# A change to a kernel

A Trainium2 kernel in raw Bass for eight cores. Each change is traced through the code before it is run; then its result is given, and at the end why.

## The reference

~~~python
import jax, jax.numpy as jnp
from jax import lax
import numpy as np
D_MODEL = 1024
BATCH = 32
SEQ = 2048
DEPTH = 2
HEAD_DIM = 64
N_Q_HEADS = 16
N_KV_HEADS = 4
GQA_GROUP = N_Q_HEADS // N_KV_HEADS
ATTN_WIDTH = N_Q_HEADS * HEAD_DIM
KV_WIDTH = N_KV_HEADS * HEAD_DIM
WINDOW = 128
BLOCK = WINDOW
CONV_WIDTH = D_MODEL
CONV_K = 3
D_FF = 4 * D_MODEL
RMS_EPS = 1e-6
NEG_INF = -1e30
IN_SPLIT_SIZES = (ATTN_WIDTH, KV_WIDTH, KV_WIDTH, CONV_WIDTH, CONV_WIDTH, CONV_WIDTH, D_MODEL, D_MODEL)
IN_COLS = sum(IN_SPLIT_SIZES)
kernel_name = "hybrid_swa_sink_alibi_shortconv_gated_block"
def rmsnorm(x, g):
    xf = x.astype(jnp.float32)
    y = xf * lax.rsqrt(jnp.mean(xf * xf, axis=-1, keepdims=True) + RMS_EPS)
    return (y * g.astype(jnp.float32)).astype(x.dtype)
def alibi_slopes():
    h = np.arange(1, N_Q_HEADS + 1, dtype=np.float32)
    return jnp.asarray(np.power(np.float32(2.0), -8.0 * h / N_Q_HEADS), dtype=jnp.float32)
def sliding_window_sink_attention(q, k, v, sinks):
    B, S = q.shape[0], q.shape[1]
    nblk = S // BLOCK
    qb = q.reshape(B, nblk, BLOCK, N_KV_HEADS, GQA_GROUP, HEAD_DIM)
    kb = k.reshape(B, nblk, BLOCK, N_KV_HEADS, HEAD_DIM)
    vb = v.reshape(B, nblk, BLOCK, N_KV_HEADS, HEAD_DIM)
    pad = ((0, 0), (1, 0), (0, 0), (0, 0), (0, 0))
    k_band = jnp.concatenate([jnp.pad(kb[:, :-1], pad), kb], axis=2)
    v_band = jnp.concatenate([jnp.pad(vb[:, :-1], pad), vb], axis=2)
    qb = jnp.moveaxis(qb, 1, 0)
    k_band = jnp.moveaxis(k_band, 1, 0)
    v_band = jnp.moveaxis(v_band, 1, 0)
    r = jnp.arange(BLOCK)[:, None]
    j = jnp.arange(2 * BLOCK)[None, :]
    dist = BLOCK + r - j
    in_window = (dist >= 0) & (dist < WINDOW)
    slopes = alibi_slopes().reshape(N_KV_HEADS, GQA_GROUP)
    bias = -slopes[:, :, None, None] * dist.astype(jnp.float32)[None, None]
    sink = sinks.astype(jnp.float32).reshape(1, N_KV_HEADS, GQA_GROUP, 1, 1)
    scale = HEAD_DIM ** -0.5
    def one_block(args):
        qi, ki, vi, i = args
        s = jnp.einsum('bqhgd,bkhd->bhgqk', qi, ki, preferred_element_type=jnp.float32) * scale + bias
        valid = in_window & ((i - 1) * BLOCK + j >= 0)
        s = jnp.where(valid, s, NEG_INF)
        m = jnp.maximum(jnp.max(s, axis=-1, keepdims=True), sink)
        p = jnp.exp(s - m)
        denom = jnp.sum(p, axis=-1, keepdims=True) + jnp.exp(sink - m)
        return jnp.einsum('bhgqk,bkhd->bqhgd', (p / denom).astype(vi.dtype), vi)
    out = lax.map(one_block, (qb, k_band, v_band, jnp.arange(nblk)))
    return jnp.moveaxis(out, 0, 1).reshape(B, S, ATTN_WIDTH)
def gated_short_conv(b_gate, c_gate, u, conv_w, conv_b):
    y = c_gate * u
    z = lax.conv_general_dilated(
        y, conv_w[:, None, :], window_strides=(1,), padding=[(CONV_K - 1, 0)],
        dimension_numbers=('NWC', 'WIO', 'NWC'), feature_group_count=CONV_WIDTH)
    return b_gate * (z + conv_b)
def setup_inputs(seed: int = 0) -> dict:
    key = jax.random.key(seed)
    ks = jax.random.split(key, 18)
    f32 = jnp.float32
    nrm = lambda k, shape, s: jax.random.normal(k, shape, f32) * s
    return {
        "x": nrm(ks[0], (BATCH, SEQ, D_MODEL), 1.0),
        "g_mix": 1.0 + nrm(ks[1], (DEPTH, D_MODEL), 0.02),
        "w_in": nrm(ks[2], (DEPTH, D_MODEL, IN_COLS), D_MODEL ** -0.5),
        "b_gates": nrm(ks[3], (DEPTH, 2 * D_MODEL), 0.02),
        "sinks": nrm(ks[4], (DEPTH, N_Q_HEADS), 1.0),
        "w_attn_out": nrm(ks[5], (DEPTH, ATTN_WIDTH, D_MODEL), ATTN_WIDTH ** -0.5),
        "conv_w": nrm(ks[6], (DEPTH, CONV_K, CONV_WIDTH), CONV_K ** -0.5),
        "conv_b": nrm(ks[7], (DEPTH, CONV_WIDTH), 0.02),
        "w_conv_out": nrm(ks[8], (DEPTH, CONV_WIDTH, D_MODEL), CONV_WIDTH ** -0.5),
        "w_o": nrm(ks[9], (DEPTH, D_MODEL, D_MODEL), D_MODEL ** -0.5),
        "g_mlp": 1.0 + nrm(ks[10], (DEPTH, D_MODEL), 0.02),
        "w_up": nrm(ks[11], (DEPTH, D_MODEL, D_FF), D_MODEL ** -0.5),
        "w_down": nrm(ks[12], (DEPTH, D_FF, D_MODEL), D_FF ** -0.5),
        "g_final": 1.0 + nrm(ks[13], (D_MODEL,), 0.02),
    }
def reference(x, g_mix, w_in, b_gates, sinks, w_attn_out, conv_w, conv_b, w_conv_out, w_o,
              g_mlp, w_up, w_down, g_final):
    B, S, _ = x.shape
    split_idx = list(np.cumsum(IN_SPLIT_SIZES)[:-1])
    for l in range(DEPTH):
        h = rmsnorm(x, g_mix[l])
        proj = jnp.einsum('bsd,dc->bsc', h, w_in[l])
        q, k, v, cb, cc, cu, ga, gc = jnp.split(proj, split_idx, axis=-1)
        q = q.reshape(B, S, N_Q_HEADS, HEAD_DIM)
        k = k.reshape(B, S, N_KV_HEADS, HEAD_DIM)
        v = v.reshape(B, S, N_KV_HEADS, HEAD_DIM)
        y_attn = jnp.einsum('bse,ed->bsd', sliding_window_sink_attention(q, k, v, sinks[l]), w_attn_out[l])
        y_conv = jnp.einsum('bse,ed->bsd', gated_short_conv(cb, cc, cu, conv_w[l], conv_b[l]), w_conv_out[l])
        gate_a = jax.nn.sigmoid(ga + b_gates[l, :D_MODEL])
        gate_c = jax.nn.sigmoid(gc + b_gates[l, D_MODEL:])
        merged = gate_a * y_attn + gate_c * y_conv
        x = x + jnp.einsum('bsd,de->bse', merged, w_o[l])
        h2 = rmsnorm(x, g_mlp[l])
        u = jnp.square(jax.nn.relu(jnp.einsum('bsd,df->bsf', h2, w_up[l])))
        x = x + jnp.einsum('bsf,fd->bsd', u, w_down[l])
    return rmsnorm(x, g_final)
~~~

## The kernel

This version passes the check below.

~~~python
import numpy as np
import ml_dtypes
import concourse.bass as bass
import concourse.mybir as mybir
from concourse.bass_utils import run_bass_kernel_spmd
F32 = mybir.dt.float32
BF16 = mybir.dt.bfloat16
AF = mybir.ActivationFunctionType
ALU = mybir.AluOpType
D = 1024
KC = 8
T = 512
NBLK = 4
L_FULL = 2
SEQ = 2048
N_CORES = 8
NQH = 16
HD = 64
EPS = 1e-6
NWSLOT = 5
NPSB = 8
SPASS = (1, 2, 0, 1, 2)
XP = 4
WP = 4
TDMA = 3
OQ, OK_, OV, OCB, OCC, OCU, OGA, OGC = 0, 1024, 1280, 1536, 2560, 3584, 4608, 5632
HE = [0, 1, 2, 3, 8, 9, 10, 11]
HO = [4, 5, 6, 7, 12, 13, 14, 15]
def _win_perm():
    cols = []
    for c in range(8):
        cols += list(range(OQ + HE[c] * 64, OQ + HE[c] * 64 + 64))
        cols += list(range(OQ + HO[c] * 64, OQ + HO[c] * 64 + 64))
    cols += list(range(OK_, OK_ + 256))
    cols += list(range(OV, OV + 256))
    for i in range(8):
        cols += list(range(OCC + 128 * i, OCC + 128 * i + 128))
        cols += list(range(OCU + 128 * i, OCU + 128 * i + 128))
        cols += list(range(OCB + 128 * i, OCB + 128 * i + 128))
        cols += list(range(OGC + 128 * i, OGC + 128 * i + 128))
    cols += list(range(OGA, OGA + 1024))
    return np.asarray(cols, dtype=np.int64)
MQ, MKV, MC, MGA = 0, 1024, 1536, 5632
def _tile_catalogue():
    t = [("win", 0, MQ, 512), ("win", 0, MQ + 512, 512), ("win", 0, MKV, 512)]
    t += [("win", 0, MC + 512 * i, 512) for i in range(8)]
    t += [("wco", 0, 512 * jg, 512) for jg in range(2)]
    for jg in range(2):
        t += [("win", 0, MGA + 512 * jg, 512), ("wao", 0, 512 * jg, 512)]
    t += [("wo", 0, 512 * og, 512) for og in range(2)]
    t += [("wup", 0, 512 * fg, 512) for fg in range(8)]
    t += [("wdn", 1024 * kq, 512 * og, 512) for og in range(2) for kq in range(4)]
    return t
T512 = _tile_catalogue()
TIDX = {k: i for i, k in enumerate(T512)}
class Prog:
    ENG = ["pe", "act", "dve", "pool", "sp"]
    def __init__(self):
        self.q = {e: [] for e in self.ENG}
        self.cnt = {}
        self.seen = {e: {} for e in self.ENG}
        self.lastw = {}
        self.readers = {}
    def op(self, eng, fn, reads=(), writes=(), inc=True, dma=None):
        deps = {}
        def add(t):
            if t is None:
                return
            s, v = t
            if v > deps.get(s, 0):
                deps[s] = v
        for r in reads:
            add(self.lastw.get(r))
        for w in writes:
            add(self.lastw.get(w))
            rd = self.readers.get(w)
            if rd:
                for s, v in rd.items():
                    add((s, v))
        waits = []
        seen = self.seen[eng]
        for s, v in deps.items():
            if s == "pe" and eng == "pe":
                continue
            if v > seen.get(s, 0):
                waits.append((s, v))
                seen[s] = v
        if dma is not None:
            self.cnt[dma] = self.cnt.get(dma, 0) + 16
            tok = (dma, self.cnt[dma])
            incspec = (dma, 16)
        elif inc:
            self.cnt[eng] = self.cnt.get(eng, 0) + 1
            tok = (eng, self.cnt[eng])
            incspec = (eng, 1)
        else:
            tok = (eng, self.cnt.get(eng, 0) + 1)
            incspec = None
        self.q[eng].append((waits, fn, incspec))
        for r in reads:
            rd = self.readers.setdefault(r, {})
            if tok[1] > rd.get(tok[0], 0):
                rd[tok[0]] = tok[1]
        for w in writes:
            self.lastw[w] = tok
            self.readers[w] = {}
        return tok
    def final_wait(self, eng, toks):
        waits = []
        for s, v in toks:
            if v > self.seen[eng].get(s, 0):
                waits.append((s, v))
                self.seen[eng][s] = v
        self.q[eng].append((waits, None, None))
    def sem_keys(self):
        return list(self.cnt.keys())
def build_program(ntiles, depth, tiles_per_seq=4, dbg=None):
    nc = bass.Bass("TRN2", target_bir_lowering=False)
    L = depth
    dt = nc.dram_tensor
    N512 = len(T512)
    x_d = dt("x", [ntiles, 128, KC * T], F32, kind="ExternalInput").ap()
    out_d = dt("out", [ntiles, 128, KC * T], F32, kind="ExternalOutput").ap()
    w512_d = dt("w512", [L, N512, 128, KC * 512], F32, kind="ExternalInput").ap()
    NPV = L * 64 + 8
    pvec_d = dt("pvec", [128, NPV], F32, kind="ExternalInput").ap()
    sink_d = dt("sinkb", [128, L * 16], F32, kind="ExternalInput").ap()
    etab_d = dt("etab", [128, 2 * 16 * 128], F32, kind="ExternalInput").ap()
    idb_d = dt("identb", [128, 128], BF16, kind="ExternalInput").ap()
    scr512 = dt("wscr512", [L, N512, 128, KC * 512], BF16, kind="Internal").ap()
    sb = nc.alloc_sbuf_tensor
    big = sb("big", [128, 32, T], BF16)
    xT = sb("xT", [128, 2, KC, T], F32)
    hb = sb("hb", [128, KC, T], BF16)
    mbuf = sb("mbuf", [128, KC, T], F32)
    kT = sb("kT", [128, L, 2, 5 * 128], BF16)
    Vt = sb("Vt", [128, L, 5, 4 * 65], BF16)
    etab = sb("etab_s", [128, 2, 16, 128], F32)
    PT = sb("PT", [128, 4, 1024], BF16)
    sexp = sb("sexp", [128, 4, T], F32)
    ccs = sb("ccs", [128, T], F32)
    yb = sb("yb", [128, 2, T + 2], F32)
    zb = sb("zb", [128, 2, T], F32)
    yh = sb("yh", [128, L, 8, 2], F32)
    attn_n = sb("attn_n", [128, 3, D], BF16)
    den = sb("den", [128, 2, 8], F32)
    rden = sb("rden", [128, 2, 8], F32)
    wk = sb("wk", [128, 5, T], F32)
    ssb = sb("ssb", [128, T], BF16)
    mse = sb("mse", [128, T], F32)
    rst = sb("rst", [128, 3, T], F32)
    wbuf = sb("wbuf", [128, NWSLOT, KC, 512], BF16)
    pvec = sb("pvec_s", [128, NPV], F32)
    hbias = sb("hbias", [128, L, 16], F32)
    sexpk = sb("sinkexp", [128, L * 16], F32)
    epsc = sb("epsc", [128, 1], F32)
    identb = sb("identb_s", [128, 128], BF16)
    ones = sb("ones", [128, 128], BF16)
    psf = nc.alloc_psum_tensor("psf", [128, NPSB, 512], F32)
    P = Prog()
    P.sbuf_left = nc.sbuf_bytes_remaining
    def col(name, l, c):
        base = {"g_mix": 0, "g_mlp": 8, "b_ga": 16, "b_gc": 24, "cw0": 32, "cw1": 40, "cw2": 48, "cb": 56}[name]
        o = l * 64 + base + c
        return pvec[:, o:o + 1]
    def gfin(c):
        o = L * 64 + c
        return pvec[:, o:o + 1]
    PV_, SK_, ET_, ID_, ON_, EP_, HBI_ = [("c", i) for i in range(7)]
    def emit_xload(t, pieces=XP, after=()):
        b = t % 2
        n = KC // pieces
        for p in range(pieces):
            P.op("sp", lambda e, t=t, b=b, p=p, n=n: e.dma_start(
                out=xT[:, b, p * n:(p + 1) * n, :].rearrange("q a n -> q (a n)"),
                in_=x_d[t, :, p * n * T:(p + 1) * n * T]),
                reads=after, writes=[("xT", b, p * n + i) for i in range(n)], dma=("xl", b, p))
    P.op("sp", lambda e: e.dma_start(out=pvec[:], in_=pvec_d), writes=[PV_], dma=("cst", 0))
    emit_xload(0, KC)
    X0 = [("xT", 0, KC - 1)]
    P.op("sp", lambda e: e.dma_start(out=sexpk[:], in_=sink_d), reads=X0, writes=[SK_], dma=("cst", 1))
    P.op("sp", lambda e: e.dma_start(out=identb[:], in_=idb_d), reads=X0, writes=[ID_], dma=("cst", 2))
    P.op("sp", lambda e: e.dma_start(out=etab[:].rearrange("p a h q -> p (a h q)"), in_=etab_d), reads=X0, writes=[ET_], dma=("cst", 3))
    P.q["sp"][-1][0].append((("w", 1), 16))
    P.op("dve", lambda e: e.memset(ones[:], 1.0), writes=[ON_])
    P.op("dve", lambda e: e.memset(epsc[:], EPS), writes=[EP_])
    P.op("dve", lambda e: e.memset(Vt[:], 1.0), writes=[("V", l, s) for l in range(L) for s in range(5)])
    for l in range(L):
        P.op("dve", lambda e, l=l: e.tensor_scalar(hbias[:, l, :], pvec[:, l * 64 + 16:l * 64 + 32], 0.5, None, ALU.mult),
             reads=[PV_], writes=[HBI_])
    wtiles = []
    sp_at = []
    cur = {"t": 0}
    def wget(kind, l, r0, c0, ncol):
        i = len(wtiles)
        slot = i % NWSLOT
        res = ("w", slot)
        rd = dict(P.readers.get(res, {}))
        wtiles.append(((kind, l, r0, c0, ncol), slot, rd, cur["t"]))
        fill = i // NWSLOT + 1
        P.lastw[res] = (res, 16 * fill)
        P.readers[res] = {}
        P.cnt[res] = 16 * fill
        if i == 0:
            for p in range(WP - 1):
                P.lastw[("wf", p)] = (("wf", p), 16)
                P.cnt[("wf", p)] = 16
        sp_at.append(len(P.q["sp"]))
        return slot
    def emit_weight_dmas():
        seen = P.seen["pool"]
        q = P.q["pool"]
        st_cnt = {}
        stored = {}
        stores = []
        def need(s, v, waits):
            if v > seen.get(s, 0):
                waits.append((s, v))
                seen[s] = v
        nth = {}
        for i, ((kind, l, r0, c0, ncol), slot, rd, t_) in enumerate(wtiles):
            idx = TIDX[(kind, r0, c0, ncol)]
            scr = scr512[l, idx]
            srcf = w512_d[l, idx]
            key = (l, idx)
            if key not in nth:
                nth[key] = len(nth)
            fill = i // NWSLOT + 1
            waits = []
            for s, v in rd.items():
                need(s, v, waits)
            if i in (1, 2):
                need(("xl", 0, KC // 2 * i - 1), 16, waits)
            if st_cnt.get(slot, 0):
                need(("ws", slot), st_cnt[slot], waits)
            dst = wbuf[:, slot, :, 0:ncol]
            if key in stored:
                need(stored[key][0], stored[key][1], waits)
                s_ = scr.rearrange("p (kc n) -> p kc n", kc=KC)
            else:
                s_ = srcf.rearrange("p (kc n) -> p kc n", kc=KC)
            np_ = WP if i == 0 else 1
            n_ = KC // np_
            for p in range(np_):
                q.append((waits if p == 0 else [], (lambda e, dst=dst, s_=s_, p=p, n_=n_: e.dma_start(
                    out=dst[:, p * n_:(p + 1) * n_, :], in_=s_[:, p * n_:(p + 1) * n_, :])),
                    (("w", slot) if p == np_ - 1 else ("wf", p), 16)))
            if key not in stored and t_ == (1 if nth[key] < 10 else SPASS[nth[key] % len(SPASS)]):
                st_cnt[slot] = st_cnt.get(slot, 0) + 16
                P.cnt[("ws", slot)] = st_cnt[slot]
                stored[key] = (("ws", slot), st_cnt[slot])
                d_ = scr.rearrange("p (kc n) -> p kc n", kc=KC)
                stores.append((sp_at[max(i - 1, 0)], ([(("w", slot), 16 * fill)], (lambda e, dst=dst, d_=d_: e.dma_start(
                    out=d_, in_=dst)), (("ws", slot), 16))))
        for at, item in reversed(stores):
            P.q["sp"].insert(at, item)
    psstate = {"n": 0, "ring": list(range(NPSB))}
    def psget():
        r = psstate["ring"]
        b = r[psstate["n"] % len(r)]
        psstate["n"] += 1
        return b
    rr = {}
    def ring(name, n):
        v = rr.get(name, 0)
        rr[name] = v + 1
        return v % n
    def mm(b, lhsT, rhs, start, stop, reads, inc):
        P.op("pe", lambda e: e.matmul(psf[:, b, :], lhsT, rhs, start=start, stop=stop),
             reads=reads, writes=[("ps", b)], inc=inc)
    def mm_group(b, slot, c0, src):
        for kc in range(KC):
            ap, res = src(kc)
            mm(b, wbuf[:, slot, kc, c0:c0 + 128], ap, kc == 0, kc == KC - 1, [("w", slot), res], kc == KC - 1)
    def mm_outer(bs, slot, src):
        for kc in range(KC):
            ap, res = src(kc)
            p = kc * WP // KC
            wres = ("wf", p) if len(wtiles) == 1 and p < WP - 1 else ("w", slot)
            for c, b in enumerate(bs):
                mm(b, wbuf[:, slot, kc, c * 128:(c + 1) * 128], ap, kc == 0, kc == KC - 1,
                   [wres, res], kc == KC - 1)
    def bigc(i):
        return big[:, i, :]
    H0, Q0, CV0, AT0 = 0, 8, 16, 24
    def s_hb(kc):
        return hb[:, kc, :], ("hb", kc)
    def s_h0(kc):
        return bigc(H0 + kc), ("big", H0 + kc)
    def s_cv(kc):
        return bigc(CV0 + kc), ("big", CV0 + kc)
    def s_at(kc):
        return bigc(AT0 + kc), ("big", AT0 + kc)
    def stat_chunk(xb, kc):
        acc = sexp[:, 0, :]
        if kc == 0:
            P.op("act", lambda e: e.activation(acc, xT[:, xb, kc, :], AF.Square),
                 reads=[("xT", xb, kc)], writes=[("sx", 0)])
            return
        s = 1 + ring("sq", 3)
        P.op("act", lambda e: e.activation(sexp[:, s, :], xT[:, xb, kc, :], AF.Square),
             reads=[("xT", xb, kc)], writes=[("sx", s)])
        if kc == KC - 1:
            P.op("dve", lambda e: e.tensor_tensor(ssb[:], acc, sexp[:, s, :], ALU.add),
                 reads=[("sx", 0), ("sx", s)], writes=[("ssb",)])
        else:
            P.op("dve", lambda e: e.tensor_tensor(acc, acc, sexp[:, s, :], ALU.add),
                 reads=[("sx", 0), ("sx", s)], writes=[("sx", 0)])
    def stat_mm():
        b = psget()
        mm(b, ones[:], ssb[:], True, True, [ON_, ("ssb",)], True)
        return b
    def stat_fin(b, r, power):
        P.op("act", lambda e: e.activation(mse[:], psf[:, b, :], AF.Ln, bias=epsc[:, 0:1], scale=1.0 / D),
             reads=[("ps", b), EP_], writes=[("mse",)])
        P.op("act", lambda e: e.activation(rst[:, r, :], mse[:], AF.Exp, scale=power),
             reads=[("mse",)], writes=[("rst", r)])
    R1, R2, RF = 0, 1, 2
    def norm_chunk(dst, dres, xb, kc, g, r):
        P.op("dve", lambda e: e.scalar_tensor_tensor(dst, xT[:, xb, kc, :], g, rst[:, r, :], ALU.mult, ALU.mult),
             reads=[("xT", xb, kc), ("rst", r), PV_], writes=[dres])
    def h_ahead(xb, kc):
        norm_chunk(hb[:, kc, :], ("hb", kc), xb, kc, col("g_mix", 0, kc), R1)
    def emit_final(t, pieces):
        xb = t % 2
        for kc in range(KC):
            norm_chunk(xT[:, xb, kc, :], ("xT", xb, kc), xb, kc, gfin(kc), RF)
            if (kc + 1) % (KC // pieces) == 0:
                n = KC // pieces
                k0 = kc + 1 - n
                P.op("sp", lambda e, k0=k0, n=n: e.dma_start(
                    out=out_d[t, :, k0 * T:(k0 + n) * T],
                    in_=xT[:, xb, k0:k0 + n, :].rearrange("q a n -> q (a n)")),
                    reads=[("xT", xb, k0 + i) for i in range(n)], dma=("xo", xb, kc))
    fin = []
    for kc in range(KC):
        P.op("dve", lambda e, kc=kc: e.tensor_scalar(hb[:, kc, :], xT[:, 0, kc, :], col("g_mix", 0, kc), None, ALU.mult),
             reads=[("xT", 0, kc), PV_], writes=[("hb", kc)])
        stat_chunk(0, kc)
    def emit_layer(t, l):
        xb = t % 2
        first = (t % tiles_per_seq == 0)
        last_of_seq = (t % tiles_per_seq == tiles_per_seq - 1)
        late = l > 0 or t == 0
        s_h = s_h0 if late else s_hb
        psstate["ring"] = list(range(NPSB))
        def q_evict(b, c):
            if not late:
                P.op("act", lambda e: e.activation(bigc(Q0 + c), psf[:, b, :], AF.Copy, scale=0.125),
                     reads=[("ps", b)], writes=[("big", Q0 + c)])
            else:
                P.op("dve", lambda e: e.scalar_tensor_tensor(bigc(Q0 + c), psf[:, b, :], 0.125, rst[:, R1, :], ALU.mult, ALU.mult),
                     reads=[("ps", b), ("rst", R1)], writes=[("big", Q0 + c)])
        def h_mix(kc):
            norm_chunk(bigc(H0 + kc), ("big", H0 + kc), xb, kc, col("g_mix", l, kc), R1)
        slot = wget("win", l, 0, MQ, 512)
        bs = [psget() for _ in range(4)]
        mm_outer(bs, slot, s_hb)
        if late:
            stat_fin(stat_mm(), R1, -0.5)
            h_mix(0)
            h_mix(1)
        for c in range(4):
            q_evict(bs[c], c)
        if late:
            for kc in range(2, KC):
                h_mix(kc)
        slot = wget("win", l, 0, MQ + 512, 512)
        for c in range(4):
            b = psget()
            mm_group(b, slot, c * 128, s_hb)
            if fin and c == 0:
                stat_fin(stat_mm(), RF, -0.5)
            q_evict(b, 4 + c)
        slot = wget("win", l, 0, MKV, 512)
        for cc_ in range(2):
            b = psget()
            mm_group(b, slot, cc_ * 128, s_hb)
            if late:
                P.op("dve", lambda e, b=b, cc_=cc_: e.tensor_tensor(kT[:, l, cc_, 128:640], psf[:, b, :], rst[:, R1, :], ALU.mult),
                     reads=[("ps", b), ("rst", R1)], writes=[("kT", l, 1 + s_) for s_ in range(4)])
            else:
                P.op("act", lambda e, b=b, cc_=cc_: e.activation(kT[:, l, cc_, 128:640], psf[:, b, :], AF.Copy),
                     reads=[("ps", b)], writes=[("kT", l, 1 + s_) for s_ in range(4)])
        for blk in range(NBLK):
            b = psget()
            for kc in range(KC):
                ap, res = s_h(kc)
                P.op("pe", lambda e, b=b, slot=slot, kc=kc, blk=blk, ap=ap: e.matmul(
                    psf[:, b, 0:256], ap[:, blk * 128:(blk + 1) * 128], wbuf[:, slot, kc, 256:512],
                    start=(kc == 0), stop=(kc == KC - 1)),
                    reads=[("w", slot), res], writes=[("ps", b)], inc=(kc == KC - 1))
            P.op("act", lambda e, b=b, blk=blk: e.activation(
                Vt[:, l, 1 + blk, :].rearrange("p (g d) -> p g d", g=4)[:, :, 0:64],
                psf[:, b, 0:256].rearrange("p (g d) -> p g d", g=4), AF.Copy),
                reads=[("ps", b)], writes=[("V", l, 1 + blk)])
        if fin:
            emit_final(fin.pop(0), XP)
        if t == 0 and l == 0:
            P.op("act", lambda e: e.activation(sexpk[:], sexpk[:], AF.Exp), reads=[SK_], writes=[SK_])
        emit_mix(t, l, s_h, first, last_of_seq)
        psstate["ring"] = list(range(NPSB))
        gq = []
        def ga(j, sg):
            bg = psget()
            mm_group(bg, sg, (j % 4) * 128, s_h)
            gs = ring("gate", 3)
            P.op("act", lambda e: e.activation(wk[:, gs, :], psf[:, bg, :], AF.Tanh, bias=hbias[:, l, j:j + 1], scale=0.5),
                 reads=[("ps", bg), HBI_], writes=[("wk", gs)])
            gq.append(gs)
        def ya(j, sw):
            by = psget()
            mm_group(by, sw, (j % 4) * 128, s_at)
            gs = gq.pop(0)
            ts = 3 + ring("tmpb", 2)
            P.op("dve", lambda e: e.scalar_tensor_tensor(wk[:, ts, :], wk[:, gs, :], 1.0, psf[:, by, :], ALU.add, ALU.mult),
                 reads=[("ps", by), ("wk", gs)], writes=[("wk", ts)])
            P.op("dve", lambda e: e.tensor_tensor(bigc(CV0 + j), wk[:, ts, :], mbuf[:, j, :], ALU.add),
                 reads=[("wk", ts), ("m", j)], writes=[("big", CV0 + j)])
        sgs, sws = {}, {}
        seq = [("g", 0), ("g", 1), ("g", 2)]
        for j in range(8):
            seq.append(("y", j))
            if j + 3 < 8:
                seq.append(("g", j + 3))
        for kind, j in seq:
            if kind == "g":
                if j // 4 not in sgs:
                    sgs[j // 4] = wget("win", l, 0, MGA + 512 * (j // 4), 512)
                ga(j, sgs[j // 4])
            else:
                if j // 4 not in sws:
                    sws[j // 4] = wget("wao", l, 0, 512 * (j // 4), 512)
                ya(j, sws[j // 4])
        def wo_evict(b, j):
            P.op("dve", lambda e: e.scalar_tensor_tensor(xT[:, xb, j, :], psf[:, b, :], 0.5, xT[:, xb, j, :], ALU.mult, ALU.add),
                 reads=[("ps", b), ("xT", xb, j)], writes=[("xT", xb, j)])
            P.op("act", lambda e: e.activation(hb[:, j, :], xT[:, xb, j, :], AF.Copy, scale=col("g_mlp", l, j)),
                 reads=[("xT", xb, j), PV_], writes=[("hb", j)])
        slot = wget("wo", l, 0, 0, 512)
        bs = [psget() for _ in range(4)]
        mm_outer(bs, slot, s_cv)
        for j in range(4):
            wo_evict(bs[j], j)
        slot = wget("wo", l, 0, 512, 512)
        for j in range(4, 8):
            b = psget()
            mm_group(b, slot, (j - 4) * 128, s_cv)
            wo_evict(b, j)
            stat_chunk(xb, j - 4)
        def up_evict(b, f):
            rs = ring("relu", 3)
            P.op("act", lambda e: e.activation(wk[:, rs, :], psf[:, b, :], AF.Relu),
                 reads=[("ps", b)], writes=[("wk", rs)])
            P.op("dve", lambda e: e.tensor_tensor(bigc(f), wk[:, rs, :], wk[:, rs, :], ALU.mult),
                 reads=[("wk", rs)], writes=[("big", f)])
        for fg in range(8):
            slot = wget("wup", l, 0, 512 * fg, 512)
            if fg == 0:
                bs = [psget() for _ in range(4)]
                mm_outer(bs, slot, s_hb)
                for ff in range(4):
                    up_evict(bs[ff], ff)
                continue
            for ff in range(4):
                b = psget()
                mm_group(b, slot, ff * 128, s_hb)
                up_evict(b, 4 * fg + ff)
                if fg == 1:
                    stat_chunk(xb, 4 + ff)
            if fg == 2:
                stat_fin(stat_mm(), R2, -1.0)
        ahead = l == L - 1 and t + 1 < ntiles
        if ahead:
            nxb = (t + 1) % 2
        for og in range(2):
            bs = [psget() for _ in range(4)]
            for kq in range(4):
                slot = wget("wdn", l, 1024 * kq, 512 * og, 512)
                for jj in range(4):
                    for kc in range(KC):
                        f = kq * 8 + kc
                        mm(bs[jj], wbuf[:, slot, kc, jj * 128:(jj + 1) * 128], bigc(f), f == 0, f == 31,
                           [("w", slot), ("big", f)], kc == KC - 1)
                if og == 0 and ahead:
                    if kq == 0:
                        for kc in range(KC):
                            stat_chunk(nxb, kc)
                    if kq == 1:
                        stat_fin(stat_mm(), R1, -0.5)
            if og == 0 and ahead:
                for kc in range(KC):
                    h_ahead(nxb, kc)
            for jj in range(4):
                j = 4 * og + jj
                ts = 3 + ring("tmpb", 2)
                P.op("dve", lambda e, b=bs[jj], ts=ts: e.tensor_tensor(wk[:, ts, :], psf[:, b, :], rst[:, R2, :], ALU.mult),
                     reads=[("ps", bs[jj]), ("rst", R2)], writes=[("wk", ts)])
                P.op("dve", lambda e, ts=ts, j=j: e.tensor_tensor(xT[:, xb, j, :], wk[:, ts, :], xT[:, xb, j, :], ALU.add),
                     reads=[("wk", ts), ("xT", xb, j)], writes=[("xT", xb, j)])
                if l + 1 < L:
                    P.op("act", lambda e, j=j: e.activation(hb[:, j, :], xT[:, xb, j, :], AF.Copy, scale=col("g_mix", l + 1, j)),
                         reads=[("xT", xb, j), PV_], writes=[("hb", j)])
            for j in range(4 * og, 4 * og + 4):
                stat_chunk(xb, j)
    def emit_mix(t, l, s_h, first, last_of_seq):
        psstate["ring"] = [4, 5, 6, 7]
        fill = []
        cv = {"prev": None}
        def emit_cb():
            slot_, i_, s_ = cv["prev"]
            bcb = psget()
            mm_group(bcb, slot_, 256, s_h)
            P.op("dve", lambda e: e.tensor_tensor(bigc(CV0 + i_), psf[:, bcb, :], zb[:, s_, :], ALU.mult),
                 reads=[("ps", bcb), ("z", s_)], writes=[("big", CV0 + i_)])
        cslot = {}
        def conv_c(i):
            cslot[i] = wget("win", l, 0, MC + 512 * i, 512)
            bcc = psget()
            mm_group(bcc, cslot[i], 0, s_h)
            P.op("act", lambda e: e.activation(ccs[:], psf[:, bcc, :], AF.Copy),
                 reads=[("ps", bcc)], writes=[("ccs",)])
        def conv_u(i):
            bcu = psget()
            mm_group(bcu, cslot[i], 128, s_h)
            s = ring("conv", 2)
            if first:
                P.op("dve", lambda e: e.memset(yb[:, s, 0:2], 0.0), writes=[("ybh", s)])
            else:
                P.op("dve", lambda e: e.tensor_copy(yb[:, s, 0:2], yh[:, l, i, :]),
                     reads=[("yh", l, i)], writes=[("ybh", s)])
            P.op("dve", lambda e: e.tensor_tensor(yb[:, s, 2:T + 2], psf[:, bcu, :], ccs[:], ALU.mult),
                 reads=[("ps", bcu), ("ccs",)], writes=[("yb", s)])
            P.op("act", lambda e: e.activation(zb[:, s, :], yb[:, s, 2:T + 2], AF.Identity, bias=col("cb", l, i), scale=col("cw2", l, i)),
                 reads=[("yb", s), PV_], writes=[("z", s)])
            P.op("dve", lambda e: e.scalar_tensor_tensor(zb[:, s, :], yb[:, s, 1:T + 1], col("cw1", l, i), zb[:, s, :], ALU.mult, ALU.add),
                 reads=[("yb", s), ("ybh", s), ("z", s)], writes=[("z", s)])
            P.op("dve", lambda e: e.scalar_tensor_tensor(zb[:, s, :], yb[:, s, 0:T], col("cw0", l, i), zb[:, s, :], ALU.mult, ALU.add),
                 reads=[("yb", s), ("ybh", s), ("z", s)], writes=[("z", s)])
            if not last_of_seq:
                P.op("dve", lambda e: e.tensor_copy(yh[:, l, i, :], yb[:, s, T:T + 2]),
                     reads=[("yb", s)], writes=[("yh", l, i)])
            cv["prev"] = (cslot[i], i, s)
        def gc(j):
            bg = psget()
            mm_group(bg, cslot[j], 384, s_h)
            P.op("act", lambda e: e.activation(mbuf[:, j, :], psf[:, bg, :], AF.Tanh, bias=hbias[:, l, 8 + j:9 + j], scale=0.5),
                 reads=[("ps", bg), HBI_], writes=[("m", j)])
        sws = {}
        def yc(j):
            if j // 4 not in sws:
                sws[j // 4] = wget("wco", l, 0, 512 * (j // 4), 512)
            by = psget()
            mm_group(by, sws[j // 4], (j % 4) * 128, s_cv)
            P.op("dve", lambda e: e.scalar_tensor_tensor(mbuf[:, j, :], mbuf[:, j, :], 1.0, psf[:, by, :], ALU.add, ALU.mult),
                 reads=[("ps", by), ("m", j)], writes=[("m", j)])
        for i in range(8):
            fill.append(lambda i=i: conv_c(i))
            if i > 0:
                fill.append(emit_cb)
            fill.append(lambda i=i: conv_u(i))
            if i < 6:
                fill.append(lambda i=i: gc(i))
        fill.append(emit_cb)
        fill.append(lambda: gc(6))
        fill.append(lambda: gc(7))
        for j in range(8):
            fill.append(lambda j=j: yc(j))
        def F(n):
            for _ in range(n):
                if fill:
                    fill.pop(0)()
        def emit_scores(blk, gp, st):
            kbs = [1] if (first and blk == 0) else [0, 1]
            for kb in kbs:
                slot_k = blk + kb
                for p in range(2):
                    b = 2 * kb + p
                    P.op("pe", lambda e, p=p, b=b, slot_k=slot_k: e.matmul(
                        psf[:, b, :].rearrange("p (a q) -> p a q", a=4),
                        kT[p * 64:(p + 1) * 64, l, gp, slot_k * 128:(slot_k + 1) * 128],
                        big[p * 64:(p + 1) * 64, Q0 + 4 * gp:Q0 + 4 * gp + 4, blk * 128:(blk + 1) * 128],
                        start=True, stop=True),
                        reads=[("kT", l, slot_k)] + [("big", Q0 + 4 * gp + a) for a in range(4)],
                        writes=[("ps", b)], inc=True)
            for kb in kbs:
                sx = [("sx", 2 * kb), ("sx", 2 * kb + 1)]
                P.op("act", lambda e, kb=kb: e.activation(sexp[:, 2 * kb:2 * kb + 2, :], psf[:, 2 * kb:2 * kb + 2, :], AF.Exp),
                     reads=[("ps", 2 * kb), ("ps", 2 * kb + 1)], writes=sx)
                P.op("dve", lambda e, kb=kb: e.tensor_tensor(
                    PT[:, 2 * st + kb, :],
                    sexp[:, 2 * kb:2 * kb + 2, :].rearrange("p a n -> p (a n)"),
                    etab[:, kb, 8 * gp:8 * gp + 8, :].rearrange("p a n -> p (a n)"), ALU.mult),
                    reads=sx + [ET_], writes=[("PT", 2 * st + kb)])
            return blk, gp, st, kbs
        by_dma = t >= TDMA
        ablk = [ring("an", 3) for _ in range(NBLK)]
        def emit_pv(unit):
            blk, gp, st, kbs = unit
            an = ablk[blk]
            for p in range(2):
                g = 2 * gp + p
                for a in range(4):
                    for ki, kb in enumerate(kbs):
                        P.op("pe", lambda e, a=a, kb=kb, ki=ki, p=p, g=g: e.matmul(
                            psf[:, p, a * 65:(a + 1) * 65], PT[:, 2 * st + kb, p * 512 + a * 128:p * 512 + (a + 1) * 128],
                            Vt[:, l, blk + kb, g * 65:(g + 1) * 65], start=(ki == 0), stop=(ki == len(kbs) - 1)),
                            reads=[("PT", 2 * st + kb), ("V", l, blk + kb)], writes=[("ps", p)],
                            inc=(a == 3 and ki == len(kbs) - 1))
            ds = ring("den", 2)
            pv = psf[:, 0:2, 0:260].rearrange("p b (a d) -> p b a d", a=4)
            bk = [("ps", 0), ("ps", 1)]
            P.op("dve", lambda e: e.tensor_tensor(
                den[:, ds, :].rearrange("p (b a) -> p b a", b=2), pv[:, :, :, 64],
                sexpk[:, l * 16 + 8 * gp:l * 16 + 8 * gp + 8].rearrange("p (b a) -> p b a", b=2), ALU.add),
                reads=bk + [SK_], writes=[("den", ds)])
            P.op("dve", lambda e: e.reciprocal(rden[:, ds, :], den[:, ds, :]),
                 reads=[("den", ds)], writes=[("rden", ds)])
            P.op("dve", lambda e: e.tensor_tensor(
                attn_n[:, an, gp * 512:(gp + 1) * 512].rearrange("p (b a d) -> p b a d", b=2, a=4),
                pv[:, :, :, 0:64],
                rden[:, ds, :].rearrange("p (b a) -> p b a", b=2).unsqueeze(3).broadcast_to([128, 2, 4, 64]), ALU.mult),
                reads=bk + [("rden", ds)], writes=[("attn_n", an, 2 * gp), ("attn_n", an, 2 * gp + 1)])
        def emit_tr(blk):
            an = ablk[blk]
            if by_dma:
                P.op("sp", lambda e: e.dma_start_transpose(
                    out=big[:, AT0:AT0 + 8, blk * 128:(blk + 1) * 128], in_=attn_n[:, an, :]),
                    reads=[("attn_n", an, g) for g in range(4)], writes=[("big", AT0 + j) for j in range(8)], dma=("tr", blk))
                return
            b = 2
            pst = psf[:, b, :].bitcast(BF16)
            for j in range(8):
                P.op("pe", lambda e, j=j: e.transpose(pst[:, j * 128:(j + 1) * 128], attn_n[:, an, j * 128:(j + 1) * 128], identb[:]),
                     reads=[("attn_n", an, j // 2), ID_], writes=[("ps", b)], inc=(j == 7))
            P.op("act", lambda e: e.activation(
                big[:, AT0:AT0 + 8, blk * 128:(blk + 1) * 128], pst.rearrange("p (a q) -> p a q", a=8), AF.Copy),
                reads=[("ps", b)], writes=[("big", AT0 + j) for j in range(8)])
        units = [(blk, gp) for blk in range(NBLK) for gp in range(2)]
        pend = None
        tr = []
        for n, (blk, gp) in enumerate(units):
            u = emit_scores(blk, gp, n % 2)
            F(1 if by_dma and n > 3 else 2)
            if tr:
                emit_tr(tr.pop(0))
            if pend is not None:
                emit_pv(pend)
                if pend[1] == 1 and by_dma:
                    emit_tr(pend[0])
                elif pend[1] == 1:
                    tr.append(pend[0])
            F(3 if by_dma or n < 7 else 1)
            pend = u
        emit_pv(pend)
        if by_dma:
            emit_tr(pend[0])
        while fill:
            F(1)
        if not by_dma:
            emit_tr(pend[0])
        if not last_of_seq:
            P.op("dve", lambda e: e.tensor_copy(kT[:, l, :, 0:128], kT[:, l, :, 512:640]),
                 reads=[("kT", l, 4)], writes=[("kT", l, 0)])
            P.op("dve", lambda e: e.tensor_copy(Vt[:, l, 0, :], Vt[:, l, 4, :]),
                 reads=[("V", l, 4)], writes=[("V", l, 0)])
    for t in range(ntiles):
        cur["t"] = t
        for l in range(L):
            emit_layer(t, l)
            if l == 0 and t + 1 < ntiles:
                emit_xload(t + 1, after=[("big", H0)] if t == 0 else ())
        fin.append(t)
    psstate["ring"] = list(range(NPSB))
    stat_fin(stat_mm(), RF, -0.5)
    emit_final(fin.pop(0), KC)
    emit_weight_dmas()
    P.final_wait("sp", [(k, v) for k, v in P.cnt.items() if isinstance(k, tuple) and k[0] == "xo"])
    sems = {}
    for k in P.sem_keys():
        nm = "s_" + ("_".join(str(z) for z in k) if isinstance(k, tuple) else str(k))
        sems[k] = nc.alloc_semaphore(nm)
    def runner(name):
        def body(e):
            for waits, fn, inc in P.q[name]:
                for s, v in waits:
                    e.wait_ge(sems[s], v)
                if fn is None:
                    continue
                ins = fn(e)
                if inc is not None:
                    ins.then_inc(sems[inc[0]], inc[1])
        return body
    with nc.Block() as block:
        block.tensor(runner("pe"))
        block.scalar(runner("act"))
        block.vector(runner("dve"))
        block.gpsimd(runner("pool"))
        block.sync(runner("sp"))
    return nc, P
def host_consts(depth):
    slopes = np.power(np.float32(2.0), -8.0 * np.arange(1, NQH + 1, dtype=np.float32) / NQH).astype(np.float32)
    j = np.arange(128)[:, None]
    r = np.arange(128)[None, :]
    et = np.zeros((128, 2, NQH, 128), dtype=np.float32)
    for h in range(NQH):
        dprev = (128 + r - j).astype(np.float32)
        dcur = (r - j).astype(np.float32)
        et[:, 0, h, :] = np.where(j > r, np.exp(-slopes[h] * np.maximum(dprev, 0.0)), 0.0)
        et[:, 1, h, :] = np.where(j <= r, np.exp(-slopes[h] * np.maximum(dcur, 0.0)), 0.0)
    identb = np.eye(128, dtype=np.float32).astype(ml_dtypes.bfloat16)
    return et.reshape(128, -1), identb
def prep_weights(inputs, depth):
    L = depth
    perm = _win_perm()
    ws = {
        "win": np.asarray(inputs["w_in"], dtype=np.float32)[:L][:, :, perm],
        "wao": np.asarray(inputs["w_attn_out"], dtype=np.float32),
        "wco": np.asarray(inputs["w_conv_out"], dtype=np.float32),
        "wo": np.asarray(inputs["w_o"], dtype=np.float32),
        "wup": np.asarray(inputs["w_up"], dtype=np.float32),
        "wdn": np.asarray(inputs["w_down"], dtype=np.float32),
    }
    def tiled(tiles):
        out = np.empty((L, len(tiles), 128, KC * tiles[0][3]), dtype=np.float32)
        for l in range(L):
            for i, (kind, r0, c0, n) in enumerate(tiles):
                blk = ws[kind][l, r0:r0 + 1024, c0:c0 + n]
                out[l, i] = blk.reshape(KC, 128, n).transpose(1, 0, 2).reshape(128, KC * n)
        return out
    def cols(v):
        return np.asarray(v, dtype=np.float32).reshape(8, 128).T
    pv = np.zeros((128, L * 64 + 8), dtype=np.float32)
    for l in range(L):
        o = l * 64
        pv[:, o + 0:o + 8] = cols(inputs["g_mix"][l])
        pv[:, o + 8:o + 16] = cols(inputs["g_mlp"][l])
        pv[:, o + 16:o + 24] = cols(np.asarray(inputs["b_gates"])[l, :D])
        pv[:, o + 24:o + 32] = cols(np.asarray(inputs["b_gates"])[l, D:])
        pv[:, o + 32:o + 40] = cols(np.asarray(inputs["conv_w"])[l, 0])
        pv[:, o + 40:o + 48] = cols(np.asarray(inputs["conv_w"])[l, 1])
        pv[:, o + 48:o + 56] = cols(np.asarray(inputs["conv_w"])[l, 2])
        pv[:, o + 56:o + 64] = cols(inputs["conv_b"][l])
    pv[:, L * 64:L * 64 + 8] = cols(inputs["g_final"])
    sinkb = np.ascontiguousarray(np.broadcast_to(np.asarray(inputs["sinks"], dtype=np.float32)[:L].reshape(1, L * 16), (128, L * 16)))
    et, identb = host_consts(L)
    shared = {
        "w512": tiled(T512),
        "pvec": pv, "sinkb": sinkb, "etab": et, "identb": identb,
    }
    return shared
_CACHE = {}
def run(inputs, depth=L_FULL, seq=SEQ, dbg=None):
    x = np.asarray(inputs["x"], dtype=np.float32)
    B, S, _ = x.shape
    assert S == seq and B % N_CORES == 0
    bpc = B // N_CORES
    tiles_per_seq = S // T
    ntiles = bpc * tiles_per_seq
    key = (ntiles, depth, tiles_per_seq, dbg)
    if key not in _CACHE:
        _CACHE[key] = build_program(ntiles, depth, tiles_per_seq, dbg)[0]
    nc = _CACHE[key]
    shared = prep_weights(inputs, depth)
    in_maps = []
    for c in range(N_CORES):
        m = dict(shared)
        xc = x[c * bpc:(c + 1) * bpc].reshape(ntiles, T, KC, 128)
        m["x"] = np.ascontiguousarray(xc.transpose(0, 3, 2, 1)).reshape(ntiles, 128, KC * T)
        in_maps.append(m)
    res = run_bass_kernel_spmd(nc, in_maps, core_ids=list(range(N_CORES)))
    outs = [np.asarray(r["out"], dtype=np.float32).reshape(ntiles, 128, KC, T).transpose(0, 3, 2, 1).reshape(bpc, S, D)
            for r in res.results]
    return np.concatenate(outs, axis=0)
def kernel(**inputs):
    return run(inputs)
~~~

## The check

Each version is built for the chip and then run in the instruction-level simulator with its race detector on. The run must end, and the outputs must be finite and agree with the reference within bounds. A version can fail by a data race, a semaphore race, a deadlock, NaN or inf, wrong values, a read of memory that it has not written, or a refusal by the build. The simulator fills memory that was never written with NaN and refuses most reads of bytes that still belong to an earlier tile. The race detector takes semaphore waits and drains, with what follows from them, as order. Queue order serves between TensorE's matmuls and transposes, except in the row-tile case below; on another engine it does not order a compute instruction's write after an earlier compute instruction's read, whatever the distance. It also counts as data races, when nothing orders them, two engines on one PSUM bank and 32-partition quadrant, reads included; two matmuls from different row tiles of one tiling mode into one bank and quadrant; and two Pool instructions in which different Q7 cores both read or both write the same 16 partitions, the cores being counted from each operand's start partition. A wait on an engine's compute instruction covers its earlier compute instructions. Most reads of SBUF or PSUM bytes last written under another tensor's name are refused, padding included.

## Change 1, to the kernel above

~~~diff
--- before.py
+++ after.py
@@ -19,7 +19,7 @@
 EPS = 1e-6
 NWSLOT = 5
 NPSB = 8
-SPASS = (1, 2, 0, 1, 2)
+SPASS = (1, 2, 3, 2, 0, 3, 2, 1, 3, 2)
 XP = 4
 WP = 4
 TDMA = 3
@@ -125,7 +125,7 @@
     NPV = L * 64 + 8
     pvec_d = dt("pvec", [128, NPV], F32, kind="ExternalInput").ap()
     sink_d = dt("sinkb", [128, L * 16], F32, kind="ExternalInput").ap()
-    etab_d = dt("etab", [128, 2 * 16 * 128], F32, kind="ExternalInput").ap()
+    dist_d = dt("dist", [128, 2 * 128], F32, kind="ExternalInput").ap()
     idb_d = dt("identb", [128, 128], BF16, kind="ExternalInput").ap()
     scr512 = dt("wscr512", [L, N512, 128, KC * 512], BF16, kind="Internal").ap()
     sb = nc.alloc_sbuf_tensor
@@ -180,8 +180,7 @@
     X0 = [("xT", 0, KC - 1)]
     P.op("sp", lambda e: e.dma_start(out=sexpk[:], in_=sink_d), reads=X0, writes=[SK_], dma=("cst", 1))
     P.op("sp", lambda e: e.dma_start(out=identb[:], in_=idb_d), reads=X0, writes=[ID_], dma=("cst", 2))
-    P.op("sp", lambda e: e.dma_start(out=etab[:].rearrange("p a h q -> p (a h q)"), in_=etab_d), reads=X0, writes=[ET_], dma=("cst", 3))
-    P.q["sp"][-1][0].append((("w", 1), 16))
+    P.op("sp", lambda e: e.dma_start(out=ccs[:, 0:256], in_=dist_d), reads=X0, writes=[("ccs",)], dma=("cst", 3))
     P.op("dve", lambda e: e.memset(ones[:], 1.0), writes=[ON_])
     P.op("dve", lambda e: e.memset(epsc[:], EPS), writes=[EP_])
     P.op("dve", lambda e: e.memset(Vt[:], 1.0), writes=[("V", l, s) for l in range(L) for s in range(5)])
@@ -358,6 +357,11 @@
         mm_outer(bs, slot, s_hb)
         if late:
             stat_fin(stat_mm(), R1, -0.5)
+        if t == 0 and l == 0:
+            for h in range(NQH):
+                P.op("act", lambda e, h=h: e.activation(etab[:, :, h, :], ccs[:, 0:256].rearrange("p (b r) -> p b r", b=2), AF.Exp,
+                                                        scale=-(2.0 ** (-8.0 * (h + 1) / NQH))),
+                     reads=[("ccs",)], writes=[ET_])
             h_mix(0)
             h_mix(1)
         for c in range(4):
@@ -699,17 +703,11 @@
         block.sync(runner("sp"))
     return nc, P
 def host_consts(depth):
-    slopes = np.power(np.float32(2.0), -8.0 * np.arange(1, NQH + 1, dtype=np.float32) / NQH).astype(np.float32)
     j = np.arange(128)[:, None]
     r = np.arange(128)[None, :]
-    et = np.zeros((128, 2, NQH, 128), dtype=np.float32)
-    for h in range(NQH):
-        dprev = (128 + r - j).astype(np.float32)
-        dcur = (r - j).astype(np.float32)
-        et[:, 0, h, :] = np.where(j > r, np.exp(-slopes[h] * np.maximum(dprev, 0.0)), 0.0)
-        et[:, 1, h, :] = np.where(j <= r, np.exp(-slopes[h] * np.maximum(dcur, 0.0)), 0.0)
+    d = np.concatenate([np.where(j > r, 128 + r - j, 3000), np.where(j <= r, r - j, 3000)], axis=1).astype(np.float32)
     identb = np.eye(128, dtype=np.float32).astype(ml_dtypes.bfloat16)
-    return et.reshape(128, -1), identb
+    return d, identb
 def prep_weights(inputs, depth):
     L = depth
     perm = _win_perm()
@@ -743,10 +741,10 @@
         pv[:, o + 56:o + 64] = cols(inputs["conv_b"][l])
     pv[:, L * 64:L * 64 + 8] = cols(inputs["g_final"])
     sinkb = np.ascontiguousarray(np.broadcast_to(np.asarray(inputs["sinks"], dtype=np.float32)[:L].reshape(1, L * 16), (128, L * 16)))
-    et, identb = host_consts(L)
+    d, identb = host_consts(L)
     shared = {
         "w512": tiled(T512),
-        "pvec": pv, "sinkb": sinkb, "etab": et, "identb": identb,
+        "pvec": pv, "sinkb": sinkb, "dist": d, "identb": identb,
     }
     return shared
 _CACHE = {}
~~~

### Trace

1. Hunks in order.
 - `SPASS` goes from 5 entries to 10. It picks the tile pass `t_` in which each weight is stored to `wscr512`, through semaphores `("ws", slot)`.
 - The DRAM input `etab` becomes `dist`, [128, 256] fp32.
 - The sync queue's etab load becomes a load into `ccs[:, 0:256]` with semaphore `("cst", 3)`. The hand-added wait `(("w", 1), 16)` goes.
 - In `emit_layer`, after `stat_fin(stat_mm(), R1, -0.5)`, an `if t == 0 and l == 0:` is inserted with 16 ScalarE Exp ops filling `etab`. The lines `h_mix(0)` and `h_mix(1)` follow it.
 - `host_consts` returns `d` in place of the exponent table, and the input map follows.

2. `SPASS`. The test is `t_ == (1 if nth[key] < 10 else SPASS[nth[key] % len(SPASS)])`. Entries are 0 to 3 and passes are 0 to 15, so every key finds a pass. For nth = 14 the entry is index 4, value 0: stored in pass 0. For nth = 12 it is 3: passes 0 to 3 read the fp32 source and pass 4 reads scratch. The scratch read is ordered by `need(stored[key][0], stored[key][1], waits)`, so it waits for the store's full count. Refilling the slot waits on `("ws", slot)` through `st_cnt`, and the store waits on `16 * fill`. Each slot's stores are therefore serial, and no semaphore carries two of them in flight.

3. Can a store in pass 3 deadlock the sync queue, now that `by_dma = t >= TDMA` puts transposes there? A store of tile i sits at `sp_at[i-1]` and blocks until fill i lands, which needs the readers of tile i-5. A cycle would need one of those readers to depend on a transpose emitted after `wget` of tile i-1. Late readers are `emit_cb` and `gc(6)` (one tile behind), and the `wao`/`MGA` pairs (about two tiles behind). All readers of tile i-5 are thus emitted before `wget` i-1, and what they need from the sync queue sits ahead of the store. No cycle.

4. The removed wait `(("w", 1), 16)` only delayed the large etab load behind a weight fill. No buffer of that load was touched by slot 1, so it carried no data order.

5. `ccs` as staging. The writer is the DMA under `("ccs",)`; the readers are the 16 Exp ops with `reads=[("ccs",)]`, which wait for `("cst", 3)` at 16. The Trainium skill says the full 16 means all data has landed. The next writer is `conv_c(0)`, `activation(ccs[:], ...)`, with `writes=[("ccs",)]`: `op` adds the recorded ScalarE reads, and only `pe` skips its own semaphore. So the overwrite waits for the sixteenth Exp. The shape is 256 columns out of 512, viewed as (2, 128).

6. `etab` writes. For h = 0, 1, ..., 15 each op writes `etab[:, :, h, :]`, shape [128, 2, 128] fp32, from a source of the same shape. All 16 slices are written before `emit_scores` reads them with `reads=sx + [ET_]`; the last writer's count covers the earlier ones. Input, output and an immediate scale are ordinary ScalarE operands in SBUF.

7. Is the table still right? Valid distances 0 to 127 give exp(-slope·d), as before. Masked entries use 3000: with slope 2^-0.5 the result underflows to 0, but for h = 15 the slope is 2^-8 and the result is exp(-11.7), about 8e-6, where the old table had 0. With up to 128 masked keys the leak is of order 1e-3 of one unit-weight key, near bf16 rounding. The bound of the check is not printed; this by itself looks minor. Head order is unchanged, since index h was used in natural order before too.

8. The inserted `if`. The text now reads, by indentation:
 `if late:` / `stat_fin(...)`, then
 `if t == 0 and l == 0:` / the loop / `h_mix(0)` / `h_mix(1)`.
 The two context lines have 12 spaces, so they belong to the new `if`, not to `if late:`. Does anything else still produce chunks 0 and 1? The later `if late:` has `for kc in range(2, KC): h_mix(kc)`, which covers only 2 to 7.

9. Trips by hand.
 - t = 0, l = 0: late is true; chunks 0 and 1 are written, then 2 to 7. Right.
 - t = 0, l = 1: late is true, `s_h = s_h0`; the new `if` is false. Chunks 2 to 7 are written, and 0 and 1 are not.
 - t = 1, l = 0: late is false, `s_h = s_hb`, filled by `h_ahead`; nothing is lost.
 - t = 1 to 15, l = 1: the same omission as t = 0, l = 1.

10. What do `big[:, 0, :]` and `big[:, 1, :]` hold in layer 1? The last writer is `up_evict`, `tensor_tensor(bigc(f), ...)` with f = 0 and 1 in layer 0's MLP: squared ReLU activations. They are written memory under the same tensor name, so there is no unwritten read. Dependencies on `("big", 0)` still hold through `lastw`, so no race arises either.

11. Who consumes them in layer 1? Q and K use `s_hb`, so they stay right. The V matmuls take `s_h(kc)` for kc = 0 and 1, as do `conv_c`, `conv_u`, `emit_cb`, `gc` and `ga`. A quarter of the 1024 contraction rows (256) are therefore nonnegative MLP values in place of the normalised input, at similar or larger magnitude. V, the convolution branch and both gates of layer 1 are wrong in every tile. The attention exponentials come from Q and K, and tanh saturates, so everything stays finite.

12. `host_consts` and `prep_weights`: `d` is [128, 256] and matches `dist_d`; `identb` is unchanged. Nothing else refers to `etab` as an input.

13. Weighing. The missing `h_mix(0)` and `h_mix(1)` in layer 1 are certain on every schedule and spoil every output tile. The leak at distance 3000 is far smaller. No race, cycle, illegal operand or unwritten read appears. The forecast is that the run ends with finite outputs far from the reference.

Verdict before the run: it gives wrong values (chance of passing: 3 in 100).

### Result

The version gave wrong values.

~~~text
output 0 (32, 2048, 1024): relative error 5.475e-01 (under 2e-2 is asked for); farthest at (22, 479, 925): 1.2672882080078125 for -2.5106918811798096
~~~

## Trying a fix

Steps 8 to 11 found this fault. The relative error 5.475e-01 against 2e-2, on finite output 0, fits layer 1 reading stale `big` chunks 0 and 1 in every tile. The two `h_mix` calls must run whenever `late` holds; the table loop stays limited to `t == 0 and l == 0`.

~~~diff
--- before.py
+++ after.py
@@ -363,4 +363,5 @@
                                                         scale=-(2.0 ** (-8.0 * (h + 1) / NQH))),
                      reads=[("ccs",)], writes=[ET_])
+        if late:
             h_mix(0)
             h_mix(1)
~~~

Chunks 0 and 1 are again written in every late layer, before the V, convolution and gate matmuls read them through `s_h0`; `P.op` supplies the waits. Tile 0, layer 0 keeps its present order. The remaining risk is numeric: distance 3000 leaks about 8e-6 per masked key in head 15, while valid weights sum to far more, so 2e-2 should hold. No new buffer or semaphore appears. Chance of passing: 95 in 100.

The patched version passed the check.

The pass confirms that moving the two calls out of the table block was enough, and that distance 3000 stays within 2e-2. The patch cures the fault, adds no order and gives up nothing of the change; the patched version was not run on a chip. The calls could equally go directly under the existing `if late:`, after `stat_fin(stat_mm(), R1, -0.5)`. The new `SPASS` passed too, but no run tested that hunk alone.

## Why change 1 failed

The rule comes from the code: Python indentation decides for which tiles and layers instructions are emitted. Before the change, `if late:` held both `h_mix` calls, so every layer that reads through `s_h0` wrote all eight chunks. Reads that stay ordered and find written bytes leave only the values to fail.

A chip would be harmed too: the emitted program itself omits the writes.

The trace in hindsight. The forecast was right. Steps 8 and 9 decided it, with steps 10 and 11 naming the stale data and its readers. One count in step 3 is off: the last readers of the `wao` and `MGA` tiles come at most one tile after their `wget` (the second `wao` tile is read out before the next `wget`), not about two, which only widens that step's margin.

Step 7 left the bound open; the message gives 2e-2. Recounted, exp(-3000/256) is about 8.1e-6, and 128 masked keys sum to about 1e-3 of a unit-weight key in one head. The patched version keeps the distance 3000 and passes, so the leak stays within the bound, as step 7 judged. The failing run reported finite values and the patched version passed, agreeing with steps 3, 5 and 10, which found no cycle, race or unwritten read.

To carry over. When a block with its own condition is inserted inside an existing conditional, check which condition now owns the lines after it, and run every layer and tile for which the old condition held. Reused buffers hold finite stale data, so a lost write can show only as wrong values.
